# A change to a kernel

A Trainium2 kernel in raw Bass. Each change is traced through the code before it is run; then its result is given, and at the end why.

## The inputs

From the reference program:

~~~python
D_MODEL = 1024
BATCH = 1
SEQ = 256
DEPTH = 1
CTX_LEN = 256
GRID_W = 64
EPS = 1e-6
HG_HEADS = 4
HG_DK = 128
HG_DV = 128
HG_KDIM = HG_HEADS * HG_DK
HG_WIDTH = HG_HEADS * HG_DV
CHUNK = 32
HY_WIDTH = 512
HY_SHORT = 3
HY_EMB = 33
HY_FILTER_HIDDEN = 64
HY_FILTER_SCALE = 0.05
HY_DECAY_TARGET = 1e-2
HY_FAST_PCT = 0.3
HY_SLOW_PCT = 1.5
SPLIT_POINTS = (HG_KDIM, 2 * HG_KDIM, 3 * HG_KDIM, 3 * HG_KDIM + HG_WIDTH,
                3 * HG_KDIM + 2 * HG_WIDTH, 3 * HG_KDIM + 2 * HG_WIDTH + 3 * HY_WIDTH)
IN_WIDTH = 3 * HG_KDIM + 2 * HG_WIDTH + 3 * HY_WIDTH + 2 * D_MODEL
N_GROUPS = 4
EXPERTS_PER_GROUP = 8
TOP_K = 2
D_EXPERT = 512
F32 = jnp.float32
DEPTH_2 = 2
N_RET_HEADS = 4
RET_HEAD_DIM = 128
N_GLA_HEADS = 4
GLA_KEY_DIM = 64
GLA_VAL_DIM = 128
GLA_GATE_RANK = 16
GLA_GATE_NORM = 16.0
D_FF = 4 * D_MODEL
CHUNK_2 = 64
ROPE_BASE = 10000.0
LN2 = 0.6931471805599453
RET_W = N_RET_HEADS * RET_HEAD_DIM
GLA_K = N_GLA_HEADS * GLA_KEY_DIM
MIX_W = RET_W + GLA_V
def setup_inputs(seed=0):
    out = dict(first_inputs(seed))
    for name, value in second_inputs(seed + 1).items():
        if name != "x":
            out[name + "_2"] = value
    return out
def setup_inputs(seed=0):
    import zlib
    import numpy as np
    out = dict(_drawn_inputs(seed))
    spreads = {}
    factors = {'ctx': 8.0,
     'c_ctx': 8.0,
     'ada_b': 3.046,
     'norm1_g': 3.208,
     'hgrn_lb': 4.907,
     'hgrn_norm_g': 6.71,
     'hy_conv_b': 8.0,
     'hy_filt_b1': 3.816,
     'hy_filt_freq1': 5.273,
     'hy_filt_freq2': 6.138,
     'moe_router_g_b': 28.287,
     'moe_router_e_b': 24.729,
     'norm1_g_2': 4.085,
     'gla_gate_b_2': 3.722,
     'gla_norm_g_2': 8.0,
     'norm2_g_2': 4.344,
     'final_g_2': 2.712,
     'norm2_g': 2.979}
    for name, (base, spread) in spreads.items():
        noise = np.random.default_rng([zlib.crc32(name.encode()), seed]).standard_normal(out[name].shape)
        drawn = base * np.exp(spread * noise) if base else spread * noise
        out[name] = jnp.asarray(drawn.astype(out[name].dtype))
    for name, factor in factors.items():
        out[name] = (out[name] * factor).astype(out[name].dtype)
    return out
~~~

## The kernel

This version passes the check below. Parts that the changes do not touch are left out, as marked.

~~~python
from contextlib import ExitStack
import numpy as np
import concourse.bass as bass
from concourse import mybir
F32 = mybir.dt.float32
I32 = mybir.dt.int32
ALU = mybir.AluOpType
ACT = mybir.ActivationFunctionType
AX = mybir.AxisListType
P = 128
D = 1024
KT = D // P
L = 256
TB = L // P
EPS = 1e-6
GRID_W = 64
HG_H, HG_D, HG_C = 4, 128, 32
HY = 512
HYT = HY // P
NG, NE, FE = 4, 8, 512
NX = NG * NE
FT = FE // P
CAP = 64
NR = NG + NX
RT_H = 4
GL_H, GL_K = 4, 64
GL_T = GL_H * GL_K // P
RANK = 16
DFF = 4 * D
LAYERS = 2
IN2 = 3616
RING = 4
VEC = [("ada_b", 48), ("n1", 8), ("n2", 8), ("lb", 16), ("hg_g", 1), ("conv_w", 36), ("conv_b", 12),
# ... lines 34 to 36 left out
VOFF = {}
# ... lines 38 to 41 left out
NVEC = _n
def columns(a):
    a = np.asarray(a)
    return np.ascontiguousarray(a.reshape(-1, P).T)
def tables():
# ... lines 47 to 50 left out
    col = np.tile(np.arange(GRID_W, dtype=f), rows)
    quarter = D // 4
    omega = (f(1.0) / np.power(f(10000.0), np.arange(quarter, dtype=f) / f(quarter))).astype(f)
    def axis_emb(pos):
        a = (pos[:, None] * omega[None, :]).astype(f)
        return np.concatenate([np.sin(a), np.cos(a)], axis=-1)
# ... lines 57 to 59 left out
    ident = np.eye(P, dtype=f)
# ... lines 61 to 112 left out
def build(nc, T, out):
    ctx = ExitStack()
    with ctx:
        def sb(name, shape, dt=F32):
            return ctx.enter_context(nc.sbuf_tensor(name, shape, dt))
        sems = {}
        def S(name):
            if name not in sems:
                sems[name] = ctx.enter_context(nc.semaphore(name))
            return sems[name]
        ring = sb("ring", [P, RING, KT * 512])
        X = sb("X", [P, KT, 2 * L])
        H = sb("H", [P, KT, 2 * L])
        base = sb("base", [P, 2 * P + 2 * L])
        hmask = sb("hmask", [P, 2, P], I32)
        vecs = sb("vecs", [P, NVEC])
        silc = sb("silc", [P, 2, KT, 2])
        mod = sb("mod", [P, 3, 48, 2])
        gsc = sb("gsc", [P, 3, 2, KT, 2])
        RS = sb("RS", [P, 2 * L])
        lbc = sb("lbc", [P, 40])
        npass = sb("npass", [1, 8], I32)
        AR = 26048
        ar = sb("arena", [P, AR])
        ps = [ctx.enter_context(nc.psum_tensor(f"bank{b}", [P, 512], F32))[:, :] for b in range(8)]
        ident, ones = base[:, 0:P], base[:, P:2 * P]
        r32 = [base[:, 2 * P:2 * P + L], base[:, 2 * P + L:2 * P + 2 * L]]
        full = [ctx.enter_context(nc.semaphore(f"full{s}")) for s in range(RING)]
        used = S("ring_used")
        out_sem = S("out_stored")
        def vec(name, a=0, n=1):
            lo = VOFF[name][0] + a
            return vecs[:, lo:lo + n]
        def A(off, n):
            assert off + n <= AR, (off, n)
            return ar[:, off:off + n]
        def A3(off, a, b):
            return A(off, a * b).rearrange("p (a b) -> p a b", a=a)
        ADA1, WIN, MERGE, MOE = 0, 12, 36, 40
        NMOE = 3 * NX
# ... lines 153 to 156 left out
        END = MLP1 + 16
        WIN_ORDER = [1, 0, 3, 2, 4, 5, 6, 7, 8, 9, 10, 11]
        ADA_COLS = 384
        def cols(w, a, n):
            return w[:, bass.ds(a, n)].rearrange("(k p) n -> p k n", p=P)
        def rows(w, a, n):
            return w[bass.ds(a, n), :].rearrange("(k p) n -> p k n", p=P)
        def slot(n):
            return ring[:, n % RING, :]
        def as_cols(n, w=512):
            return slot(n)[:, 0:KT * w].rearrange("p (k n) -> p k n", k=KT)
        def as_rows(n):
            return slot(n).rearrange("p (k n) -> p k n", k=4)
# ... lines 170 to 172 left out
            def load(n, src, dst, loop=None):
                if loop is not None or n >= RING:
                    sp.wait_ge(used, (0 if loop is None else loop) + (n - RING + 1))
                sp.dma_start(dst, src).then_inc(full[n % RING], 16)
# ... lines 177 to 233 left out
        KX, KC = [k[:, :, 0:L] for k in K2], [k[:, :, L:2 * L] for k in K2]
        LX, LC = [k[:, :, 0:L] for k in L2], [k[:, :, L:2 * L] for k in L2]
        HYt = A3(12288, 12, L)
        QM, KM, QD = A3(15360, HG_H, L), A3(16384, HG_H, L), A3(17408, HG_H, L)
        SC = A3(18432, 8, P)
        KEN, KDN = A3(19456, 8, P), A3(20480, 8, P)
        ST = A3(21504, 4, 512)
        KS = A3(23552, 4, 512)
# ... lines 242 to 247 left out
        OS = A3(0, HG_H, L)
        OSQ = A3(1024, HG_H, L)
        ORS = A3(2048, HG_H, L)
        GL = A3(4096, 16, L)
        CV = A3(8192, 12, L)
        UV = A3(11264, HYT, L)
        UN = A3(17408, 2, 512)
        HFW, HINV = A3(15360, 2, 512), A3(16384, 4, L)
        YF = A3(18432, 4, 512)
        UT = A3(20480, 2, 512)
        UF = A3(21504, 4, 512)
        YB = A3(12288, HYT, L)
        MIX = A3(15360, KT, L)
        MT = A3(17408, KT, L)
        HN = A3(0, TB, D)
        WR = A3(2048, KT, NR)
        mtab = A(2400, P + CAP)
        SLT, IOTA = mtab[:, 0:P], mtab[:, P:P + CAP]
        LG = A3(2600, TB, NR)
        RKM = A3(2700, TB, NX + 4)
        CMB = A3(2800, TB, NX + 4)
        SELX = A3(2900, TB, NX)
        RT = A(3000, 1200)
        SG = A3(4300, 4, CAP)
        SGv = SG.rearrange("p (u b) c -> p u b c", u=2)
        SW = A3(4600, 4, P)
        SWv = SW.rearrange("p (u b) c -> p u b c", u=2)
        HG = A(5200, 512)
        SIL = A3(5712, FT, CAP)
        HID = A3(5968, FT, CAP)
        YS = A(6224, D)
        SWT = A(7248, L)
        RQ, RK = A3(0, 4, 512), A3(2048, 4, 512)
        RV, GV = A3(4096, 4, 512), A3(6144, 4, 512)
        YT = A3(8192, 8, 512)
        GQ, GK = A3(12288, 2, 512), A3(13312, 2, 512)
        DT = A(14336, 512)
        GUP = A3(14848, 2, L)
        b2t = A(15360, 3204)
        PERM, RCOS, RSIN = b2t[:, 0:128], b2t[:, 128:384], b2t[:, 384:640]
        EF, EB = b2t[:, 640:1152].rearrange("p (a b) -> p a b", a=2), b2t[:, 1152:1664].rearrange("p (a b) -> p a b", a=2)
        R128 = [b2t[:, 1664:2176], b2t[:, 2176:2688]]
        ROWT = [b2t[:, 2688:2944], b2t[:, 2944:3200]]
        COLT = b2t[:, 3200:3204]
        gmask = A(18564, 256).bitcast(I32).rearrange("p (a b) -> p a b", a=2)
        lgam = A(18820, 24)
        RB = 18848
        Wd = [A3(RB + 2048 * b, 2, L) for b in range(2)]
        RQD = [A3(RB + 512 + 2048 * b, 2, L) for b in range(2)]
        RVD = [A(RB + 1024 + 2048 * b, 512).rearrange("p (d k v) -> p d k v", d=2, k=2) for b in range(2)]
        RKN = [A3(RB + 1536 + 2048 * b, 2, P) for b in range(2)]
        RST = [A3(RB + 1792 + 2048 * b, 2, P) for b in range(2)]
        RSC = [A3(22944 + 512 * b, 2, L) for b in range(2)]
        ROT = A3(23968, 4, L)
        GLg = A3(18848, 2, 512)
        GQM, GKM, GQD = A3(0, 2, 512), A3(1024, 2, 512), A3(2048, 2, 512)
        GKE, GKN = A3(3072, 2, 512), A3(19872, 4, L)
        GST = A(20896, 768).rearrange("p (n t v) -> p n t v", n=3, t=2)
        GSC = A3(21664, 16, P)
        GT1, GT2 = A3(23712, 2, 512), A3(24736, 2, 512)
        OB = A3(0, 4, 512)
        OQ = A3(2048, 4, 512)
        HA = A3(0, 4, 512)
        bars = {"n": 0}
        PHASES = ["filters", "projected", "scan_f", "scan_b", "hyena", "merged", "experts",
                  "l0_in", "l0_ret", "l0_gf", "l0_gb", "l0_out", "l0_mlp", "l1_in", "l1_ret", "l1_gf", "l1_gb", "l1_out", "l1_mlp"]
        def phase_end(eng, name):
            eng.drain().then_inc(S("phase"), 1)
            eng.wait_ge(S("phase"), 4 * (PHASES.index(name) + 1))
        @block.tensor
        def _(pe):
            pend = [False]
            tiles = [0]
            def mm(o, l, r, start=True, stop=True, inc=None):
                ins = nc.tensor.matmul(o, l, r, start=start, stop=stop, skip_group_check=True)
                if inc is not None:
                    ins.then_inc(S(inc), 1)
                elif pend[0]:
                    ins.then_inc(used, 1)
                    pend[0] = False
                return ins
            def tr(o, i, inc=None):
                ins = nc.tensor.transpose(o, i, ident)
                if inc is not None:
                    ins.then_inc(S(inc), 1)
            def flush():
                if pend[0]:
                    pe.drain().then_inc(used, 1)
                    pend[0] = False
            def chunk_in(n, turns=0):
                pe.wait_ge(full[n % RING], 16 * (n // RING + 1) + turns)
            def chunk_used():
                flush()
                pend[0] = True
            def tile_bank(nb=4):
                t = tiles[0]
                tiles[0] += 1
                if t >= 4:
                    pe.wait_ge(S("tile_free"), t - 3)
                return ps[t % 4]
            def stat(call, n=2 * L):
                for k in range(KT):
                    pe.wait_ge(S("squares"), 8 * call + k + 1)
                    mm(ps[6][:, 0:n], ones, H[:, k, 0:n], k == 0, k == KT - 1, "sum_ready" if k == KT - 1 else None)
            def ada(n, bank, c0, ncols=512, turns=0, blk=1, inc=None):
                chunk_in(n, turns)
                w = as_cols(n, ncols)
                nts = ncols // P
                for nt in range(nts):
                    for k in range(KT):
                        mm(ps[bank][:, (c0 + nt) * 2:(c0 + nt) * 2 + 2], w[:, k, nt * P:(nt + 1) * P], silc[:, blk, k, :],
                           k == 0, k == KT - 1, inc=inc if (nt, k) == (nts - 1, KT - 1) else None)
                chunk_used()
            def ada_taken(n, g, bank, ncols=512, turns=0, blk=1):
                pe.wait_ge(S("ada_out"), g + 1)
                ada(n, bank, 0, ncols, turns, blk, "ada_sums")
            def filters(d):
                for tb in range(2):
                    mm(ps[1 + tb], f_h2[0:64, tb * P:(tb + 1) * P], f_w3[0:64, d * 512:(d + 1) * 512], inc="filt_nat" if tb else None)
            def spectrum(d):
                pe.wait_ge(S("filt_dec"), d + 1)
                for ft in range(4):
                    o = ps[(3, 4, 5, 0)[ft]]
                    for tb in range(2):
                        tab = f_fw if d == 0 else f_tab.rearrange("p (a b) -> p a b", a=2)
                        mm(o, tab[:, tb, ft * P:(ft + 1) * P], f_nat[:, tb, :], d == 0 and tb == 0, d == 1 and tb == 1)
            pe.wait_ge(S("silu_c"), 1)
            ada_taken(0, 0, 6, blk=0)
            pe.wait_ge(S("filter_in"), 16 * 5)
            mm(ps[0][0:64, 0:L], f_w1[0:33, :], f_z[0:33, :], inc="filt_mm")
            ada_taken(1, 1, 7, blk=0)
            pe.wait_ge(S("filt_sin"), 1)
            mm(ps[0][0:64, L:2 * L], f_w2[0:64, :], f_h1[0:64, :], inc="filt_mm")
            ada_taken(2, 2, 6, blk=0)
            pe.wait_ge(S("filt_sin"), 2)
            filters(0)
            ada_taken(3, 3, 7, blk=0)
            flush()
            spectrum(0)
            filters(1)
            with pe.Fori(1, 3) as i:
                for u in range(RING):
                    ada_taken(u, i * RING + u, 6 + u % 2, 512, i * 16, blk=0)
                flush()
            spectrum(1)
            pe.drain().then_inc(S("spectrum"), 1)
            phase_end(pe, "filters")
            stat(0)
            pe.wait_ge(S("normed"), 16)
            for j, c in enumerate(WIN_ORDER[:8]):
# ... lines 398 to 411 left out
                            mm(o, H[:, k, tb * P:(tb + 1) * P], as_cols(n)[:, k, :], k == 0, k == KT - 1,
                               "tile_done" if k == KT - 1 else None)
                chunk_used()
                ada(n + 1, 7, j * 4)
            flush()
            pe.drain().then_inc(S("mod_done"), 1)
            phase_end(pe, "projected")
            for b in (4, 5):
                mm(ps[b], SC[:, 0, :], SC[:, 0:4, :], True, False)
# ... lines 421 to 469 left out
            for j in range(8, 12):
# ... lines 471 to 475 left out
                        mm(o[:, 0:L], as_cols(n)[:, k, nt * P:(nt + 1) * P], H[:, k, 0:L], k == 0, k == KT - 1,
                           "tile_done" if k == KT - 1 else None)
                chunk_used()
                ada(n + 1, 7, j * 4)
            flush()
            pe.drain().then_inc(S("mod_done"), 1)
            pe.wait_ge(S("o_inverse"), 1)
            pe.wait_ge(S("hy_in"), 16)
            pe.wait_ge(S("uv_ready"), 1)
# ... lines 485 to 545 left out
            def gather(buf):
                for k in range(KT):
                    for tb in range(TB):
                        mm(ps[4][:, k * CAP:(k + 1) * CAP], HN[:, tb, k * P:(k + 1) * P], SGv[:, buf, tb, :], tb == 0, tb == 1,
                           inc="gathered" if (k, tb) == (7, 1) else None)
# ... lines 551 to 624 left out
            for l, first, mlp in ((0, L0, MLP0), (1, L1, MLP1)):
                W = 2 * L if l == 0 else L
# ... lines 627 to 756 left out
                with pe.Fori(0, 4) as i:
                    n = mlp
                    turns = i * (32 if l == 0 else 16)
                    for u in range(2):
# ... lines 761 to 767 left out
                        n += 1
                        if l == 0:
                            for a in range(2):
                                ada_taken(n, 12 + i * 4 + u * 2 + a, 6 + a, ADA_COLS, turns)
                                n += 1
                        chunk_in(n, turns)
                        pe.wait_ge(S("hid_out"), 32 * l + j * 4 + 4)
                        for nt in range(KT):
                            pe.wait_ge(S("mlp_bank_free"), (64 + 2) * l + j * 8 + nt + 1)
                            for k in range(4):
                                mm(ps[4 + nt % 2][:, 0:W], as_rows(n)[:, k, nt * P:(nt + 1) * P], HA[:, k, 0:W], k == 0, k == 3,
                                   "mlp_mm" if k == 3 else None)
                        chunk_used()
                        n += 1
                    flush()
                if l == 1:
                    stat(ncall, L)
                phase_end(pe, f"l{l}_mlp")
        CALLS = [(0, 0, 2 * L, (0, 1)), (0, 1, L, (0,)), ("fin", 0, L, (0,)), (1, 0, 2 * L, (0, 1)), (1, 1, 2 * L, (0, 1)),
# ... lines 787 to 789 left out
        def _(act):
            A_ = nc.scalar.activation
# ... lines 792 to 794 left out
            def link(ins):
                own[0] += 1
                ins.then_inc(S("act_own"), 1)
                act.wait_ge(S("act_own"), own[0])
            def rsqrt(o, i, n):
                link(A_(o, i, ACT.Ln, scale=1.0 / n, bias=vec("eps")))
                return A_(o, o, ACT.Exp, scale=-0.5)
            def norm(call):
                b, which, N, halves = CALLS[call]
                for k in range(KT):
                    A_(H[:, k, 0:N], X[:, k, 0:N], ACT.Square).then_inc(S("squares"), 1)
                act.wait_ge(S("sum_ready"), call + 1)
                rsqrt(RS[:, 0:N], ps[6][:, 0:N], D).then_inc(S("rms_ready"), 1)
                for k in range(KT):
                    if k % 4 == 0:
                        act.wait_ge(S("scaled"), 2 * call + k // 4 + 1)
                    for s in halves:
                        c = slice(s * L, (s + 1) * L)
                        if isinstance(b, str):
                            A_(X[:, k, c], H[:, k, c], ACT.Copy, scale=vec(b, k)).then_inc(S("normed"), 1)
                        else:
                            A_(H[:, k, c], H[:, k, c], ACT.Identity, scale=gsc[:, b, which, k, s:s + 1],
                               bias=mod[:, b, 24 * which + k, s:s + 1]).then_inc(S("normed"), 1)
                        done[0] += 1
            def tile():
                t = tiles[0]
                tiles[0] += 1
                act.wait_ge(S("tile_done"), t + 1)
                return ps[t % 4]
            def take(o, i, f=ACT.Copy, **kw):
                A_(o, i, f, **kw).then_inc(S("tile_free"), 1)
            act.wait_ge(S("vecs_in"), 16)
            A_(silc[:, 0], vec("c1", 0, 16).rearrange("p (s k) -> p k s", s=2), ACT.Silu)
            A_(silc[:, 1], vec("c2", 0, 16).rearrange("p (s k) -> p k s", s=2), ACT.Silu).then_inc(S("silu_c"), 1)
            for i, h in enumerate((f_h1, f_h2)):
                act.wait_ge(S("filt_arg"), i + 1)
                A_(h[0:64, :], f_t[0:64, :], ACT.Sin).then_inc(S("filt_sin"), 1)
            act.wait_ge(S("spectrum"), 1)
            for ft in range(4):
                A_(KS[:, ft, :], ps[(3, 4, 5, 0)[ft]][:, :], ACT.Copy)
            act.wait_ge(S("lb_arg"), 1)
# ... lines 836 to 839 left out
            def gate_log(d):
                act.wait_ge(S("lb_ready"), 1)
                for h in range(HG_H):
                    i = A_(L2[d][:, h, :], L2[d][:, h, :], ACT.Ln, scale=lbc[:, 32 + 4 * d + h:33 + 4 * d + h],
                           bias=lbc[:, 24 + 4 * d + h:25 + 4 * d + h])
                i.then_inc(S("lf_ready"), 1)
            def scan_exps(d):
                act.wait_ge(S("ctx_arg"), d + 1)
                A_(KM, KM, ACT.Exp).then_inc(S("ctx_exp"), 1)
                act.wait_ge(S("hg_arg"), d + 1)
                A_(KM, QM, ACT.Exp, scale=-1.0)
                A_(QM, QM, ACT.Exp)
                A_(QD, QD, ACT.Exp).then_inc(S("hg_exp"), 1)
                act.wait_ge(S("ke_ready"), d + 1)
                A_(QD, LX[d], ACT.Exp)
                end = HG_C - 1 if d == 0 else 0
                A_(et[:, 0:32].rearrange("p (h c) -> p h c", h=4), LX[d].rearrange("p h (c k) -> p h c k", k=HG_C)[:, :, :, end], ACT.Exp)\
                    .then_inc(S("hg_exp2"), 1)
            for j, c in enumerate(WIN_ORDER[:8]):
# ... lines 859 to 873 left out
                    d = c - 1
                    act.wait_ge(S("tile_free"), tiles[0])
                    gate_log(d)
                if c == 4:
                    scan_exps(0)
            phase_end(act, "projected")
            for d in range(2):
# ... lines 881 to 896 left out
            i.then_inc(S("o_inverse"), 1)
            for nt in range(16):
                take(GL[:, nt, :], tile()[:, 0:L], ACT.Sigmoid)
            for tb in range(2):
                act.wait_ge(S("un_turned"), tb + 1)
                A_(UN[:, tb, :], ps[4 + tb][:, :], ACT.Copy).then_inc(S("un_ready"), 1)
            phase_end(act, "hyena")
            phase_end(act, "merged")
            norm(1)
            for b in range(4):
                act.wait_ge(S("h_turned"), b + 1)
                A_(HN[:, b // 2, (b % 2) * 512:(b % 2 + 1) * 512], ps[b][:, :], ACT.Copy).then_inc(S("h_natural"), 1)
            for i in range(2):
                act.wait_ge(S("rt_arg"), i + 1)
# ... lines 911 to 942 left out
            for l in range(LAYERS):
                W = 2 * L if l == 0 else L
# ... lines 945 to 976 left out
                def head_exps(h):
                    c = l * RT_H + h
                    act.wait_ge(S("r_arg"), c + 1)
                    A_(Wd[h % 2], Wd[h % 2], ACT.Exp)
                    A_(RQD[h % 2], RQD[h % 2], ACT.Exp).then_inc(S("r_exp"), 1)
# ... lines 982 to 1038 left out
                            A_(HA[:, nt, 0:W], ps[nt][:, 0:W], ACT.Relu).then_inc(S("hid_relu"), 1)
                            act.wait_ge(S("hid_relu"), n)
                            A_(HA[:, nt, 0:W], HA[:, nt, 0:W], ACT.Square).then_inc(S("hid_out"), 1)
                if l == 1:
                    act.wait_ge(S("mlp_bank_free"), 66 * 2)
                    norm(ncall)
                phase_end(act, f"l{l}_mlp")
        @block.gpsimd
        def _(pool):
            G = nc.gpsimd
            def bring(dst, src, sem):
                pool.dma_start(dst, src).then_inc(S(sem), 16)
            tall = lambda a: a.rearrange("(k p) n -> p k n", p=P)
            bring(vecs[:, :], T["vecs"], "vecs_in")
            bring(A(15360, 4096), T["hy"], "filter_in")
            bring(f_z[0:33, :], T["hy_z"], "filter_in")
            bring(f_w1[0:33, :], T["hy_filt_w1"], "filter_in")
            bring(f_w2[0:64, :], T["hy_filt_w2"], "filter_in")
            bring(f_w3[0:64, :], T["hy_filt_w3"], "filter_in")
            bring(X[:, :, 0:L], tall(T["x"]), "x_in")
            bring(X[:, :, L:2 * L], tall(T["ctx"]), "x_in")
            bring(A3(0, KT, L), tall(T["pos"]), "x_in")
            bring(base[:, :], T["base"], "x_in")
            bring(hmask[:, :, :], T["hg_mask"].rearrange("p (a b) -> p a b", a=2), "x_in")
            for name in ("filters", "projected", "scan_f", "scan_b"):
                phase_end(pool, name)
# ... lines 1065 to 1079 left out
        def _(dve):
            V = nc.vector
            own = [0]
            def link(ins):
                own[0] += 1
                ins.then_inc(S("dve_own"), 1)
                dve.wait_ge(S("dve_own"), own[0])
            def bc(ap, shape):
                return ap.broadcast_to(shape)
            def take_mod(b, lo, hi, n):
                dve.wait_ge(S("mod_done"), n)
                name, off = (("ada_b", 0), ("ada_b2", 0), ("ada_b2", 48))[b]
                link(V.tensor_tensor(mod[:, b, lo:hi, :], ps[7][:, 2 * lo:2 * hi].rearrange("p (a b) -> p a b", b=2),
                                     bc(vec(name, off + lo, hi - lo).unsqueeze(2), [P, hi - lo, 2]), ALU.add))
            def take_chunk(b, g, bank, c0, ncols):
                dve.wait_ge(S("ada_sums"), g + 1)
                m = ncols // P
                lo = VOFF["ada_b" if b == 0 else "ada_b2"][0] + (48 if b == 2 else 0)
                V.tensor_tensor(mod[:, b, bass.ds(c0, m), :], ps[bank][:, 0:2 * m].rearrange("p (a b) -> p a b", b=2),
                                bc(vecs[:, bass.ds(c0 + lo, m)].unsqueeze(2), [P, m, 2]), ALU.add).then_inc(S("ada_out"), 1)
            def gains(b):
                for w in range(2):
                    g = vec(("n1", "n1_2", "n1_2")[b] if w == 0 else ("n2", "n2_2", "n2_2")[b], 8 if b == 2 else 0, 8)
                    link(V.scalar_tensor_tensor(gsc[:, b, w], mod[:, b, 24 * w + 8:24 * w + 16, :], 1.0,
                                                bc(g.unsqueeze(2), [P, KT, 2]), ALU.add, ALU.mult))
            def norm(call):
                N = CALLS[call][2]
                dve.wait_ge(S("rms_ready"), call + 1)
                for a in range(2):
                    V.tensor_tensor(H[:, 4 * a:4 * a + 4, 0:N], X[:, 4 * a:4 * a + 4, 0:N],
                                    bc(RS[:, 0:N].unsqueeze(1), [P, 4, N]), ALU.mult).then_inc(S("scaled"), 1)
            def two(ap):
                return ap.rearrange("p (a b) -> p a b", a=2)
            dve.wait_ge(S("vecs_in"), 16)
            link(V.tensor_tensor(lbc[:, 0:8], vec("lb", 0, 8), vec("lb", 8, 8), ALU.max))
            V.tensor_tensor(lbc[:, 8:16], vec("lb", 0, 8), lbc[:, 0:8], ALU.subtract)
            V.tensor_tensor(lbc[:, 16:24], vec("lb", 8, 8), lbc[:, 0:8], ALU.subtract).then_inc(S("lb_arg"), 1)
            for k in range(2):
                dve.drain().then_inc(S("ada_out"), 1)
            TWO_PI, ROUND = 2 * np.pi, 12582912.0
            HI = 6.28125
            for i in range(2):
                take_chunk(0, i, 6 + i, 4 * i, 512)
                dve.wait_ge(S("filt_mm"), i + 1)
                a, k = f_t[0:64, :], f_nat[0:64, 0, 0:L]
                if i:
# ... lines 1126 to 1130 left out
                link(V.scalar_tensor_tensor(a, k, -HI, a, ALU.mult, ALU.add))
                link(V.scalar_tensor_tensor(a, k, -(TWO_PI - HI), a, ALU.mult, ALU.add))
                V.tensor_scalar(a, a, 3.1415925, -3.1415925, ALU.min, ALU.max).then_inc(S("filt_arg"), 1)
            take_chunk(0, 2, 6, 8, 512)
            for d in range(2):
                dve.wait_ge(S("filt_nat"), d + 1)
                for tb in range(2):
                    i = V.tensor_tensor(f_nat[:, tb, :], f_dec[:, tb, :], ps[1 + tb][:, :], ALU.mult)
                i.then_inc(S("filt_dec"), 1)
                if d == 0:
                    take_chunk(0, 3, 7, 12, 512)
            with dve.Fori(1, 3) as i:
                for u in range(RING):
                    take_chunk(0, i * RING + u, 6 + u % 2, (i * RING + u) * 4, 512)
            dve.wait_ge(S("x_in"), 16 * 5)
            V.tensor_tensor(X[:, :, 0:L], X[:, :, 0:L], A3(0, KT, L), ALU.add).then_inc(S("x_pos"), 1)
            dve.wait_ge(S("lb_exp"), 1)
            link(V.tensor_tensor(lbc[:, 0:8], lbc[:, 8:16], lbc[:, 16:24], ALU.add))
            link(V.reciprocal(lbc[:, 0:8], lbc[:, 0:8]))
            link(V.tensor_tensor(lbc[:, 24:32], lbc[:, 8:16], lbc[:, 0:8], ALU.mult))
            V.tensor_scalar(lbc[:, 32:40], lbc[:, 24:32], -1.0, 1.0, ALU.mult, ALU.add).then_inc(S("lb_ready"), 1)
            dve.wait_ge(S("ada_out"), 14)
            gains(0)
            phase_end(dve, "filters")
            dve.drain().then_inc(S("x_ready"), 1)
            norm(0)
            def scan_prep(d):
                dve.wait_ge(S("lf_ready"), d + 1)
                for h in range(HG_H):
                    V.tensor_scalar(K2[d][:, h, :], K2[d][:, h, :], lbc[:, 32 + 4 * d + h:33 + 4 * d + h], None, ALU.mult)
                one = bc(ones[:, 0:1], [P, L])
                for h in range(HG_H):
                    lc, o, lx = LC[d][:, h, :], KM[:, h, :], LX[d][:, h, :]
                    if d == 0:
                        V.tensor_tensor_scan(o[:, ::-1], one, lc[:, ::-1], 0.0, ALU.mult, ALU.add)
                        i = V.tensor_tensor_scan(lx, r32[0], lx, 0.0, ALU.mult, ALU.add)
                    else:
                        V.tensor_tensor_scan(o, one, lc, 0.0, ALU.mult, ALU.add)
                        i = V.tensor_tensor_scan(lx[:, ::-1], r32[1][:, ::-1], lx[:, ::-1], 0.0, ALU.mult, ALU.add)
                link(i)
                V.tensor_tensor(KM, KM, LC[d], ALU.subtract).then_inc(S("ctx_arg"), 1)
                v = lambda a: a.rearrange("p h (c k) -> p h c k", k=HG_C)
                mid, end = (16, 31) if d == 0 else (15, 0)
                for h in range(HG_H):
                    B = LX[d][:, h, :].rearrange("p (c k) -> p c k", k=HG_C)
                    m = bc(B[:, :, mid:mid + 1], [P, 8, HG_C])
                    e = bc(B[:, :, end:end + 1], [P, 8, HG_C])
                    V.tensor_tensor(QM[:, h, :].rearrange("p (c k) -> p c k", k=HG_C), B, m, ALU.subtract)
                    i = V.tensor_tensor(QD[:, h, :].rearrange("p (c k) -> p c k", k=HG_C), e, B, ALU.subtract)
                link(i)
                dve.wait_ge(S("ctx_exp"), d + 1)
                V.tensor_tensor(KC[d], KC[d], KM, ALU.mult).then_inc(S("kd_ready"), 1)
                dve.wait_ge(S("kd_ready"), d + 1)
                dve.drain().then_inc(S("hg_arg"), 1)
                dve.wait_ge(S("hg_exp"), d + 1)
                V.tensor_tensor(KM, KM, KX[d], ALU.mult)
                V.tensor_tensor(QM, QM, Qt, ALU.mult).then_inc(S("qm_ready"), 1)
                dve.wait_ge(S("qm_ready"), d + 1)
                V.tensor_tensor(KX[d], KX[d], QD, ALU.mult).then_inc(S("ke_ready"), 1)
                dve.wait_ge(S("hg_exp2"), d + 1)
                link(V.tensor_tensor(QD, QD, Qt, ALU.mult))
            scan_prep(0)
            link(V.memset(SC, 0.0))
            take_mod(1, 0, 32, 1)
            phase_end(dve, "projected")
            for d in range(2):
                if d == 1:
# ... lines 1198 to 1213 left out
                    link(V.tensor_tensor(o, s, bc(e, [P, 4, P]), ALU.mult))
                    V.tensor_tensor(o, o, ps[ch % 4][:, :].rearrange("p (h v) -> p h v", h=4), ALU.add).then_inc(S("states_out"), 1)
                phase_end(dve, "scan_f" if d == 0 else "scan_b")
            for i in range(12):
                link(V.tensor_scalar(CV[:, i, :], HYt[:, i, :], vec("conv_w", 12 + i), vec("conv_b", i), ALU.mult, ALU.add))
                link(V.scalar_tensor_tensor(CV[:, i, 1:L], HYt[:, i, 0:L - 1], vec("conv_w", i), CV[:, i, 1:L], ALU.mult, ALU.add))
                link(V.scalar_tensor_tensor(CV[:, i, 0:L - 1], HYt[:, i, 1:L], vec("conv_w", 24 + i), CV[:, i, 0:L - 1], ALU.mult, ALU.add))
            V.tensor_tensor(UV, CV[:, 0:4, :], CV[:, 4:8, :], ALU.mult).then_inc(S("uv_ready"), 1)
            dve.wait_ge(S("o_inverse"), 1)
            link(V.tensor_tensor(OS, OS, ORS, ALU.mult))
            link(V.scalar_tensor_tensor(OS, OS, vec("hg_g"), Gt, ALU.mult, ALU.mult))
            take_mod(1, 32, 48, 2)
            gains(1)
            dve.wait_ge(S("u_spec"), 1)
            for f in range(2):
# ... lines 1229 to 1262 left out
            def r3(off, n):
                return RT[:, off:off + 2 * n].rearrange("p (a b) -> p a b", a=2)
            def onehot_of_max(x, n, mx, cum, oh):
                link(V.tensor_reduce(mx, x, AX.X, ALU.max))
                link(V.tensor_tensor(oh, x, bc(mx, [P, TB, n]), ALU.is_equal))
                for b in range(TB):
                    i = V.tensor_tensor_scan(cum[:, b, :], bc(ones[:, 0:1], [P, n]), oh[:, b, :], 0.0, ALU.mult, ALU.add)
                link(i)
                link(V.scalar_tensor_tensor(oh, cum, 1.0, oh, ALU.is_equal, ALU.mult))
# ... lines 1272 to 1319 left out
            def onehots(e, buf, pair, half, sem, also=None):
                for tb in range(TB):
                    i = V.tensor_scalar(SGv[:, buf, tb, :], IOTA, RKM[:, tb, bass.ds(e, 1)], None, ALU.is_equal)
                i.then_inc(S(sem), 1)
                for tb in range(TB):
                    i = V.tensor_scalar(SWv[:, pair, tb, half * CAP:(half + 1) * CAP], IOTA, RKM[:, tb, bass.ds(e, 1)],
                                        CMB[:, tb, bass.ds(e, 1)], ALU.is_equal, ALU.mult)
                if also:
                    i.then_inc(S(also), 1)
# ... lines 1329 to 1363 left out
            for l in range(LAYERS):
                W = 2 * L if l == 0 else L
# ... lines 1366 to 1417 left out
                for d in range(2):
# ... lines 1419 to 1448 left out
                    for n in range(3):
                        dve.wait_ge(S("g_update"), 3 * g + max(n + 1, 2))
                        U = ps[4 + n // 2][:, (n % 2) * L:(n % 2 + 1) * L].rearrange("p (t v) -> p t v", t=2)
# ... lines 1452 to 1465 left out
                def add(t, o, gate):
                    for s in range(W // L):
                        i = V.scalar_tensor_tensor(X[:, t, s * L:(s + 1) * L], o[:, s * L:(s + 1) * L], mod[:, 1 + l, gate + t, s:s + 1],
                                                   X[:, t, s * L:(s + 1) * L], ALU.mult, ALU.add)
                    return i
# ... lines 1471 to 1475 left out
                for k in range(2):
                    dve.drain().then_inc(S("mlp_bank_free"), 1)
                phase_end(dve, f"l{l}_out")
                with dve.Fori(0, 4) as i:
                    for u in range(2):
                        if l == 0:
                            for a in range(2):
                                c = i * 4 + u * 2 + a
                                take_chunk(2, 12 + c, 6 + a, c * 3, ADA_COLS)
                        for t in range(KT):
                            dve.wait_ge(S("mlp_mm"), 64 * l + (i * 2 + u) * 8 + t + 1)
                            add(t, ps[4 + t % 2], 40).then_inc(S("mlp_bank_free"), 1)
                if l == 0:
                    dve.wait_ge(S("ada_out"), 14 + 16)
                    gains(2)
                else:
                    norm(ncall)
                    dve.wait_ge(S("normed"), 96)
                    dve.drain().then_inc(S("result_ready"), 1)
                phase_end(dve, f"l{l}_mlp")
_OUTS = [((1, L, D), "float32")]
def kernel(**inputs):
    import concourse.bacc as _bacc
    from concourse.bass_utils import run_bass_kernel_spmd as _run
    I = {k: np.asarray(v) for k, v in inputs.items()}
# ... lines 1501 to 1516 left out
    def pad(*vs):
        a = np.zeros((P, len(vs)), np.float32)
        for n, v in enumerate(vs):
            a[0:v.size, n] = v.reshape(-1)
        return a
    def spread(v):
        return np.broadcast_to(v.reshape(1, -1), (P, v.size))
# ... lines 1524 to 1537 left out
    T = {}
    feed = {}
    for name, a in arrays.items():
        feed["in_" + name] = a
        T[name] = nc.dram_tensor("in_" + name, a.shape, mybir.dt.from_np(a.dtype), kind="ExternalInput").ap()
    out = nc.dram_tensor("out_0", (D, L), F32, kind="ExternalOutput").ap()
# ... lines 1544 to 1547 left out
~~~

## The check

Each version is built for the chip and then run in the instruction-level simulator with its race detector on. The run must end, and the outputs must be finite and agree with the reference within bounds. A version can fail by a data race, a semaphore race, a deadlock, NaN or inf, wrong values, a read of memory that it has not written, or a refusal by the build. The simulator fills memory that was never written with NaN and refuses most reads of bytes that still belong to an earlier tile.

## Change 1, to the kernel above

~~~diff
--- before.py
+++ after.py
@@ -132,7 +132,8 @@
         RS = sb("RS", [P, 2 * L])
         lbc = sb("lbc", [P, 40])
         npass = sb("npass", [1, 8], I32)
-        AR = 26048
+        mrow = [sb("mod_rows", [2, 512])[:, :], RS[0:2, :]]
+        AR = 25600
         ar = sb("arena", [P, AR])
         ps = [ctx.enter_context(nc.psum_tensor(f"bank{b}", [P, 512], F32))[:, :] for b in range(8)]
         ident, ones = base[:, 0:P], base[:, P:2 * P]
@@ -304,7 +305,7 @@
         GKE, GKN = A3(3072, 2, 512), A3(19872, 4, L)
         GST = A(20896, 768).rearrange("p (n t v) -> p n t v", n=3, t=2)
         GSC = A3(21664, 16, P)
-        GT1, GT2 = A3(23712, 2, 512), A3(24736, 2, 512)
+        GT1, GT2 = A3(23712, 2, 512), A3(4096, 2, 512)
         OB = A3(0, 4, 512)
         OQ = A3(2048, 4, 512)
         HA = A3(0, 4, 512)
@@ -349,18 +350,20 @@
                 for k in range(KT):
                     pe.wait_ge(S("squares"), 8 * call + k + 1)
                     mm(ps[6][:, 0:n], ones, H[:, k, 0:n], k == 0, k == KT - 1, "sum_ready" if k == KT - 1 else None)
-            def ada(n, bank, c0, ncols=512, turns=0, blk=1, inc=None):
+            def ada(n, g, par, ncols=512, turns=0, blk=1):
+                o = ps[6 + par]
                 chunk_in(n, turns)
-                w = as_cols(n, ncols)
-                nts = ncols // P
-                for nt in range(nts):
-                    for k in range(KT):
-                        mm(ps[bank][:, (c0 + nt) * 2:(c0 + nt) * 2 + 2], w[:, k, nt * P:(nt + 1) * P], silc[:, blk, k, :],
-                           k == 0, k == KT - 1, inc=inc if (nt, k) == (nts - 1, KT - 1) else None)
+                pe.wait_ge(S("ada_out"), g + 1)
+                for k in range(KT):
+                    mm(o[0:2, 0:ncols], silc[:, blk, k, :], as_cols(n, ncols)[:, k, :], k == 0, k == KT - 1,
+                       inc="ada_rows" if k == KT - 1 else None)
                 chunk_used()
-            def ada_taken(n, g, bank, ncols=512, turns=0, blk=1):
-                pe.wait_ge(S("ada_out"), g + 1)
-                ada(n, bank, 0, ncols, turns, blk, "ada_sums")
+            def ada_turn(g, par, ncols=512):
+                pe.wait_ge(S("ada_rows_out"), g + 1)
+                m = ncols // P
+                for t in range(m):
+                    mm(ps[6 + par][:, 2 * t:2 * t + 2], mrow[par][:, t * P:(t + 1) * P], ident[0:2, 0:2],
+                       inc="ada_turned" if t == m - 1 else None)
             def filters(d):
                 for tb in range(2):
                     mm(ps[1 + tb], f_h2[0:64, tb * P:(tb + 1) * P], f_w3[0:64, d * 512:(d + 1) * 512], inc="filt_nat" if tb else None)
@@ -372,23 +375,31 @@
                         tab = f_fw if d == 0 else f_tab.rearrange("p (a b) -> p a b", a=2)
                         mm(o, tab[:, tb, ft * P:(ft + 1) * P], f_nat[:, tb, :], d == 0 and tb == 0, d == 1 and tb == 1)
             pe.wait_ge(S("silu_c"), 1)
-            ada_taken(0, 0, 6, blk=0)
+            ada(0, 0, 0, blk=0)
             pe.wait_ge(S("filter_in"), 16 * 5)
             mm(ps[0][0:64, 0:L], f_w1[0:33, :], f_z[0:33, :], inc="filt_mm")
-            ada_taken(1, 1, 7, blk=0)
+            ada(1, 1, 1, blk=0)
+            pe.wait_ge(S("base_in"), 16)
+            ada_turn(0, 0)
             pe.wait_ge(S("filt_sin"), 1)
             mm(ps[0][0:64, L:2 * L], f_w2[0:64, :], f_h1[0:64, :], inc="filt_mm")
-            ada_taken(2, 2, 6, blk=0)
+            ada(2, 2, 0, blk=0)
+            ada_turn(1, 1)
             pe.wait_ge(S("filt_sin"), 2)
             filters(0)
-            ada_taken(3, 3, 7, blk=0)
+            ada(3, 3, 1, blk=0)
+            ada_turn(2, 0)
             flush()
             spectrum(0)
             filters(1)
+            ada_turn(3, 1)
             with pe.Fori(1, 3) as i:
                 for u in range(RING):
-                    ada_taken(u, i * RING + u, 6 + u % 2, 512, i * 16, blk=0)
+                    ada(u, i * RING + u, u % 2, 512, i * 16, blk=0)
+                    if u:
+                        ada_turn(i * RING + u - 1, (u - 1) % 2)
                 flush()
+                ada_turn(i * RING + 3, 1)
             spectrum(1)
             pe.drain().then_inc(S("spectrum"), 1)
             phase_end(pe, "filters")
@@ -412,9 +423,11 @@
                             mm(o, H[:, k, tb * P:(tb + 1) * P], as_cols(n)[:, k, :], k == 0, k == KT - 1,
                                "tile_done" if k == KT - 1 else None)
                 chunk_used()
-                ada(n + 1, 7, j * 4)
+                if j:
+                    ada_turn(12 + j - 1, (j - 1) % 2)
+                ada(n + 1, 12 + j, j % 2)
             flush()
-            pe.drain().then_inc(S("mod_done"), 1)
+            ada_turn(12 + 7, 1)
             phase_end(pe, "projected")
             for b in (4, 5):
                 mm(ps[b], SC[:, 0, :], SC[:, 0:4, :], True, False)
@@ -476,9 +489,11 @@
                         mm(o[:, 0:L], as_cols(n)[:, k, nt * P:(nt + 1) * P], H[:, k, 0:L], k == 0, k == KT - 1,
                            "tile_done" if k == KT - 1 else None)
                 chunk_used()
-                ada(n + 1, 7, j * 4)
+                if j > 8:
+                    ada_turn(12 + j - 1, (j - 1) % 2)
+                ada(n + 1, 12 + j, j % 2)
             flush()
-            pe.drain().then_inc(S("mod_done"), 1)
+            ada_turn(12 + 11, 1)
             pe.wait_ge(S("o_inverse"), 1)
             pe.wait_ge(S("hy_in"), 16)
             pe.wait_ge(S("uv_ready"), 1)
@@ -768,8 +783,9 @@
                         n += 1
                         if l == 0:
                             for a in range(2):
-                                ada_taken(n, 12 + i * 4 + u * 2 + a, 6 + a, ADA_COLS, turns)
+                                ada(n, 24 + i * 4 + u * 2 + a, a, ADA_COLS, turns)
                                 n += 1
+                            ada_turn(24 + i * 4 + u * 2, 0, ADA_COLS)
                         chunk_in(n, turns)
                         pe.wait_ge(S("hid_out"), 32 * l + j * 4 + 4)
                         for nt in range(KT):
@@ -779,6 +795,8 @@
                                    "mlp_mm" if k == 3 else None)
                         chunk_used()
                         n += 1
+                        if l == 0:
+                            ada_turn(24 + i * 4 + u * 2 + 1, 1, ADA_COLS)
                     flush()
                 if l == 1:
                     stat(ncall, L)
@@ -823,12 +841,21 @@
                 return ps[t % 4]
             def take(o, i, f=ACT.Copy, **kw):
                 A_(o, i, f, **kw).then_inc(S("tile_free"), 1)
+            def ada_rows(g, par, ncols=512):
+                act.wait_ge(S("ada_rows"), g + 1)
+                A_(mrow[par][:, 0:ncols], ps[6 + par][0:2, 0:ncols], ACT.Copy).then_inc(S("ada_rows_out"), 1)
             act.wait_ge(S("vecs_in"), 16)
             A_(silc[:, 0], vec("c1", 0, 16).rearrange("p (s k) -> p k s", s=2), ACT.Silu)
             A_(silc[:, 1], vec("c2", 0, 16).rearrange("p (s k) -> p k s", s=2), ACT.Silu).then_inc(S("silu_c"), 1)
             for i, h in enumerate((f_h1, f_h2)):
+                ada_rows(i, i)
                 act.wait_ge(S("filt_arg"), i + 1)
                 A_(h[0:64, :], f_t[0:64, :], ACT.Sin).then_inc(S("filt_sin"), 1)
+            ada_rows(2, 0)
+            ada_rows(3, 1)
+            with act.Fori(1, 3) as i:
+                for u in range(RING):
+                    ada_rows(i * RING + u, u % 2)
             act.wait_ge(S("spectrum"), 1)
             for ft in range(4):
                 A_(KS[:, ft, :], ps[(3, 4, 5, 0)[ft]][:, :], ACT.Copy)
@@ -874,6 +901,7 @@
                     d = c - 1
                     act.wait_ge(S("tile_free"), tiles[0])
                     gate_log(d)
+                ada_rows(12 + j, j % 2)
                 if c == 4:
                     scan_exps(0)
             phase_end(act, "projected")
@@ -897,6 +925,8 @@
             i.then_inc(S("o_inverse"), 1)
             for nt in range(16):
                 take(GL[:, nt, :], tile()[:, 0:L], ACT.Sigmoid)
+                if nt % 4 == 3:
+                    ada_rows(20 + nt // 4, (nt // 4) % 2)
             for tb in range(2):
                 act.wait_ge(S("un_turned"), tb + 1)
                 A_(UN[:, tb, :], ps[4 + tb][:, :], ACT.Copy).then_inc(S("un_ready"), 1)
@@ -1039,6 +1069,9 @@
                             A_(HA[:, nt, 0:W], ps[nt][:, 0:W], ACT.Relu).then_inc(S("hid_relu"), 1)
                             act.wait_ge(S("hid_relu"), n)
                             A_(HA[:, nt, 0:W], HA[:, nt, 0:W], ACT.Square).then_inc(S("hid_out"), 1)
+                        if l == 0:
+                            for a in range(2):
+                                ada_rows(24 + i * 4 + u * 2 + a, a, ADA_COLS)
                 if l == 1:
                     act.wait_ge(S("mlp_bank_free"), 66 * 2)
                     norm(ncall)
@@ -1050,6 +1083,7 @@
                 pool.dma_start(dst, src).then_inc(S(sem), 16)
             tall = lambda a: a.rearrange("(k p) n -> p k n", p=P)
             bring(vecs[:, :], T["vecs"], "vecs_in")
+            bring(base[:, :], T["base"], "base_in")
             bring(A(15360, 4096), T["hy"], "filter_in")
             bring(f_z[0:33, :], T["hy_z"], "filter_in")
             bring(f_w1[0:33, :], T["hy_filt_w1"], "filter_in")
@@ -1058,7 +1092,6 @@
             bring(X[:, :, 0:L], tall(T["x"]), "x_in")
             bring(X[:, :, L:2 * L], tall(T["ctx"]), "x_in")
             bring(A3(0, KT, L), tall(T["pos"]), "x_in")
-            bring(base[:, :], T["base"], "x_in")
             bring(hmask[:, :, :], T["hg_mask"].rearrange("p (a b) -> p a b", a=2), "x_in")
             for name in ("filters", "projected", "scan_f", "scan_b"):
                 phase_end(pool, name)
@@ -1086,16 +1119,11 @@
                 dve.wait_ge(S("dve_own"), own[0])
             def bc(ap, shape):
                 return ap.broadcast_to(shape)
-            def take_mod(b, lo, hi, n):
-                dve.wait_ge(S("mod_done"), n)
-                name, off = (("ada_b", 0), ("ada_b2", 0), ("ada_b2", 48))[b]
-                link(V.tensor_tensor(mod[:, b, lo:hi, :], ps[7][:, 2 * lo:2 * hi].rearrange("p (a b) -> p a b", b=2),
-                                     bc(vec(name, off + lo, hi - lo).unsqueeze(2), [P, hi - lo, 2]), ALU.add))
-            def take_chunk(b, g, bank, c0, ncols):
-                dve.wait_ge(S("ada_sums"), g + 1)
+            def take_chunk(b, g, par, c0, ncols=512):
+                dve.wait_ge(S("ada_turned"), g + 1)
                 m = ncols // P
                 lo = VOFF["ada_b" if b == 0 else "ada_b2"][0] + (48 if b == 2 else 0)
-                V.tensor_tensor(mod[:, b, bass.ds(c0, m), :], ps[bank][:, 0:2 * m].rearrange("p (a b) -> p a b", b=2),
+                V.tensor_tensor(mod[:, b, bass.ds(c0, m), :], ps[6 + par][:, 0:2 * m].rearrange("p (a b) -> p a b", b=2),
                                 bc(vecs[:, bass.ds(c0 + lo, m)].unsqueeze(2), [P, m, 2]), ALU.add).then_inc(S("ada_out"), 1)
             def gains(b):
                 for w in range(2):
@@ -1119,7 +1147,6 @@
             TWO_PI, ROUND = 2 * np.pi, 12582912.0
             HI = 6.28125
             for i in range(2):
-                take_chunk(0, i, 6 + i, 4 * i, 512)
                 dve.wait_ge(S("filt_mm"), i + 1)
                 a, k = f_t[0:64, :], f_nat[0:64, 0, 0:L]
                 if i:
@@ -1131,18 +1158,18 @@
                 link(V.scalar_tensor_tensor(a, k, -HI, a, ALU.mult, ALU.add))
                 link(V.scalar_tensor_tensor(a, k, -(TWO_PI - HI), a, ALU.mult, ALU.add))
                 V.tensor_scalar(a, a, 3.1415925, -3.1415925, ALU.min, ALU.max).then_inc(S("filt_arg"), 1)
-            take_chunk(0, 2, 6, 8, 512)
+                take_chunk(0, i, i, 4 * i)
             for d in range(2):
                 dve.wait_ge(S("filt_nat"), d + 1)
                 for tb in range(2):
                     i = V.tensor_tensor(f_nat[:, tb, :], f_dec[:, tb, :], ps[1 + tb][:, :], ALU.mult)
                 i.then_inc(S("filt_dec"), 1)
-                if d == 0:
-                    take_chunk(0, 3, 7, 12, 512)
+                take_chunk(0, 2 + d, d, 8 + 4 * d)
             with dve.Fori(1, 3) as i:
                 for u in range(RING):
-                    take_chunk(0, i * RING + u, 6 + u % 2, (i * RING + u) * 4, 512)
-            dve.wait_ge(S("x_in"), 16 * 5)
+                    take_chunk(0, i * RING + u, u % 2, (i * RING + u) * 4)
+            dve.wait_ge(S("x_in"), 16 * 4)
+            dve.wait_ge(S("base_in"), 16)
             V.tensor_tensor(X[:, :, 0:L], X[:, :, 0:L], A3(0, KT, L), ALU.add).then_inc(S("x_pos"), 1)
             dve.wait_ge(S("lb_exp"), 1)
             link(V.tensor_tensor(lbc[:, 0:8], lbc[:, 8:16], lbc[:, 16:24], ALU.add))
@@ -1189,9 +1216,12 @@
                 V.tensor_tensor(KX[d], KX[d], QD, ALU.mult).then_inc(S("ke_ready"), 1)
                 dve.wait_ge(S("hg_exp2"), d + 1)
                 link(V.tensor_tensor(QD, QD, Qt, ALU.mult))
+            for j in range(4):
+                take_chunk(1, 12 + j, j % 2, 4 * j)
             scan_prep(0)
             link(V.memset(SC, 0.0))
-            take_mod(1, 0, 32, 1)
+            for j in range(4, 8):
+                take_chunk(1, 12 + j, j % 2, 4 * j)
             phase_end(dve, "projected")
             for d in range(2):
                 if d == 1:
@@ -1214,6 +1244,8 @@
                     link(V.tensor_tensor(o, s, bc(e, [P, 4, P]), ALU.mult))
                     V.tensor_tensor(o, o, ps[ch % 4][:, :].rearrange("p (h v) -> p h v", h=4), ALU.add).then_inc(S("states_out"), 1)
                 phase_end(dve, "scan_f" if d == 0 else "scan_b")
+            for j in range(8, 12):
+                take_chunk(1, 12 + j, j % 2, 4 * j)
             for i in range(12):
                 link(V.tensor_scalar(CV[:, i, :], HYt[:, i, :], vec("conv_w", 12 + i), vec("conv_b", i), ALU.mult, ALU.add))
                 link(V.scalar_tensor_tensor(CV[:, i, 1:L], HYt[:, i, 0:L - 1], vec("conv_w", i), CV[:, i, 1:L], ALU.mult, ALU.add))
@@ -1222,7 +1254,7 @@
             dve.wait_ge(S("o_inverse"), 1)
             link(V.tensor_tensor(OS, OS, ORS, ALU.mult))
             link(V.scalar_tensor_tensor(OS, OS, vec("hg_g"), Gt, ALU.mult, ALU.mult))
-            take_mod(1, 32, 48, 2)
+            dve.wait_ge(S("ada_out"), 2 + 24)
             gains(1)
             dve.wait_ge(S("u_spec"), 1)
             for f in range(2):
@@ -1479,14 +1511,15 @@
                 with dve.Fori(0, 4) as i:
                     for u in range(2):
                         if l == 0:
-                            for a in range(2):
-                                c = i * 4 + u * 2 + a
-                                take_chunk(2, 12 + c, 6 + a, c * 3, ADA_COLS)
+                            c = i * 4 + u * 2
+                            take_chunk(2, 24 + c, 0, c * 3, ADA_COLS)
                         for t in range(KT):
                             dve.wait_ge(S("mlp_mm"), 64 * l + (i * 2 + u) * 8 + t + 1)
                             add(t, ps[4 + t % 2], 40).then_inc(S("mlp_bank_free"), 1)
+                        if l == 0:
+                            take_chunk(2, 24 + c + 1, 1, (c + 1) * 3, ADA_COLS)
                 if l == 0:
-                    dve.wait_ge(S("ada_out"), 14 + 16)
+                    dve.wait_ge(S("ada_out"), 2 + 40)
                     gains(2)
                 else:
                     norm(ncall)
~~~

### Trace

1. Hunks in order:
 - Setup: `mrow` is a new 2 KiB row buffer plus `RS[0:2, :]`; `AR` goes from 26048 to 25600.
 - `GT2` moves to arena 4096..5120.
 - PE: `ada` forms [2, ncols] rows in bank 6+par; `ada_turn` turns them into columns of that bank. Semaphores are `ada_out`, `ada_rows`, `ada_rows_out`, `ada_turned`.
 - PE call sites: filters, projected, hyena, layer-0 MLP; `mod_done` goes.
 - ACT: `ada_rows` in the same four places.
 - Pool: `base` loads early under `base_in`.
 - DVE: `take_mod` goes, `take_chunk` waits on `ada_turned`; waits become `x_in` 64, `base_in` 16, `ada_out` 26 and 42.

2. Are the operands legal? `silc[:, blk, k, :]` is [128, 2] and the weights are [128, 512], so the output is [2, 512], exactly one bank. The turn uses `mrow` [2, 128] and `ident[0:2, 0:2]`, giving [128, 2]. All start at partition 0 and are fp32. The turn's starts clear bits over the bank, not data, as the Trainium skill's PSUM page states, so four two-column groups survive side by side. The eight-step sum is closed before any turn.

3. Does it fit? Bytes per partition: ring 65536, X and H 32768, base 3072, hmask 1024, silc 128, mod 1152, gsc 384, RS 2048, lbc 160, npass 32, arena 102400, mod_rows 2048. The sum is 210752. The SBUF page gives about 208 KiB, or about 212,800 bytes, leaving about 2,000 for `vecs` and for `et`, whose allocation is left out. `NVEC` is partly left out; its printed entries sum to 129, and the other names used point to some 300 columns. The net growth is 2048 − 1792 = 256 bytes. It should fit.

4. Do arena views exceed 25600? The largest printed are `ROT`, ending 24992, and `GT1`, ending 24736. `GT2` used to end at 25760 and has moved. Some views are left out.

5. Does new `GT2` hit live data? `RV` spans 4096..6144, `GKE` ends at 4096, and `GV` begins at 6144. `RV` belongs to retention. `GT1` already overlies `RSC[1]` (23456..23968), and `GQM` to `GKE` overlie `RQ` and `RK`, so this group lives after retention, whose `l0_ret` phase end drains all four engines. `GT2`'s uses are left out.

6. The `ada_out` count: DVE puts in 2 before any take. `ada(g)` waits for g+1, meaning takes 0..g−2, so the bank's previous user is finished. Take g−2 follows turn g−2, which was the last reader of `mrow[par]`, and ACT rewrites that buffer only after `ada_rows` g+1. Bank and row reuse are both closed by this one wait. Phase totals are 14, 26 and 42, matching the waits.

7. Filters by hand. PE: ada 0, filter mm 1, ada 1, turn 0. ACT copies row 0 before waiting for `filt_arg`. DVE forms argument 1 from `filt_mm` 1, then takes 0. PE gets `filt_sin` 1, issues mm 2, ada 2 (`ada_out` 3, take 0 done), then turn 1, for which ACT copied row 1 before argument 2. DVE forms argument 2, then takes 1. Ada 3 needs take 1. Turn 2 follows ACT's row copy; `filt_dec` 1 precedes take 2 on DVE; spectrum and filters(1) follow, then turn 3 and take 3. In the loop at i=1: ada 4 needs take 2, ada 5 take 3, turn 4, through turn 7; at i=2 ada 8 needs take 6, and it ends with turn 11. No cycle appears.

8. Does `used` keep its count? A turn's first mm carries no `inc`, so it may discharge `pend`; the chunk's matmuls precede it, and the TensorE page says matmuls complete in program order. Inside the Fori, `flush` precedes the last turn, so `pend` is False at both ends. In the MLP the closing turn discharges the second-weight chunk, and `flush` finds nothing. One increment per chunk remains.

9. Projected: could take 16, after `scan_prep(0)`, block PE? j=6 runs ada 18, needing `ada_out` 19, take 16. `scan_prep(0)` needs `scan_exps(0)`, issued by ACT at c=4, j=4, after `ada_rows(16)`. Ada 16 needs take 14, whose turn is at j=3. Take 15 needs turn 15, at j=4 before ada 16, fed by ACT's j=3 copy. DVE thus enters `scan_prep` without later PE work, meets ACT, and then takes 16. Turn 16 at j=5 uses a row copied before the exps. It drains; at the end turn 19 precedes the phase end.

10. `RS` as a row buffer: ACT's `norm(0)` waits for both `scaled` increments, so DVE has read `RS` before `ada_rows(13, 1)` overwrites two partitions. Later norms write `RS` on ACT after phase ends that drain PE past its turns. In the MLP the preceding norm has likewise waited.

11. Bank 6 in projected: `stat(0)` sums there, and PE waits for `normed` 16, after ACT's read. In hyena, bank 6 is newly written by ada 20 and 22. The head norm's banks lie in left-out PE lines before j=8 and left-out ACT lines before `o_inverse`, so whether bank 6 is among them cannot be settled.

12. Hyena: DVE now takes 20..23 before the convolutions. Turns 20..23 need PE tiles and ACT copies only; PE's `uv_ready` wait comes after turn 23. ACT copies row 20 after four tiles. The late convolution hurts only time.

13. Layer-0 MLP, first trip: ada 24 and 25 need 25 and 26 against 26 present. ACT copies both rows after its four hidden tiles; turn 24, take 24, eight adds, turn 25, take 25. Next, ada 26 needs take 24 and ada 27 take 25. Last: ada 39 needs 40, take 37; the total reaches 42 for `gains(2)`.

14. Who writes `base` before reads? Pool's `base_in` is awaited by PE before the first `ident` use and by DVE before `r32` and `ones`. Four loads remain on `x_in`, matching 64. Other printed lines hold no wait on 80.

15. No fault follows from the printed lines. The riskiest new access is ACT's write of `RS[0:2]` between norms, closed by `act.wait_ge(S("scaled"), 2 * call + k // 4 + 1)` and the phase drains. The remaining doubt is bank 6 during hyena and the unseen `GT2` uses. The forecast is that the version would pass.

Verdict before the run: it passes the check (chance of passing: 80 in 100).

### Result

The version passed the check.

## Why change 1 passed

A near version deadlocked:

~~~text
DeadlockException: Deadlock detected!
simulate(): machine quiescent with 50 timeline(s) still parked — deadlock:
  core 0 I-128: parked on SemWait { wait: SyncWait { sync_type: semaphore, id: 104, ant_name: Some("ring_used"), wait_mode: sem_ge_imm, wait_value: Some(22), wait_reg: None }, receive_overhead_ns: 0 }
  core 0 I-4284: parked on SemWait { wait: SyncWait { sync_type: semaphore, id: 115, ant_name: Some("ada_rows"), wait_mode: sem_ge_imm, wait_value: Some(17), wait_reg: None }, receive_overhead_ns: 8 }
[cut]
~~~

From that version to this one:

~~~diff
--- before.py
+++ after.py
@@ -1217,9 +1217,9 @@
                 dve.wait_ge(S("hg_exp2"), d + 1)
                 link(V.tensor_tensor(QD, QD, Qt, ALU.mult))
-            for j in range(2):
-                take_chunk(1, 12 + j, j, 4 * j)
+            for j in range(4):
+                take_chunk(1, 12 + j, j % 2, 4 * j)
             scan_prep(0)
             link(V.memset(SC, 0.0))
-            for j in range(2, 8):
+            for j in range(4, 8):
                 take_chunk(1, 12 + j, j % 2, 4 * j)
             phase_end(dve, "projected")
~~~

The tightest place is the `projected` phase, where `scan_prep(0)` makes DVE wait for ACT. The order before it is `for j in range(4):` with `take_chunk(1, 12 + j, j % 2, 4 * j)`, so takes 12 to 15 come first and `ada_out` reaches 2 + 16 = 18. At j=4, `ada(n + 1, 12 + j, j % 2)` is g = 16 and waits for 17. ACT's `ada_rows(12 + j, j % 2)` then waits for `ada_rows` 17, and only after it comes `scan_exps(0)`, which DVE awaits. Take 14 therefore must precede `scan_prep(0)`.

The near version had `range(2)` there: takes 12 and 13, `ada_out` 16. PE waits for 17, ACT for `ada_rows` 17 (the message's second parked wait), and DVE sits in `scan_prep(0)` waiting for ACT's exponentials, so it never reaches take 14. The `ring_used` wait of 22 is likely the loader stalled behind PE's unreleased chunk.

In the passing order take 15 is safe too: turn 15 precedes ada 16 on PE and its row was copied at j=3. Take 16, first wanted by ada 18, can follow. The rule is from the code: `pe.wait_ge(S("ada_out"), g + 1)` over the two increments put in at the start.

The trace in hindsight. The forecast was right. Step 9 decided it: ada 16 needs take 14, and DVE enters `scan_prep` with takes 12 to 15 done, so ACT reaches the exponentials.

Step 12 is false where it says "Turns 20..23 need PE tiles and ACT copies only": turn 22 follows ada 22, whose wait for `ada_out` 23 needs take 20, and turn 23 needs take 21. DVE issues those takes before the convolutions, so the conclusion stands.

Step 4 is false where it calls `ROT`, ending 24992, the largest printed view: `KS = A3(23552, 4, 512)` ends at 23552 + 2048 = 25600, exactly the new `AR`. It still fits, with no column to spare.

Step 15 names the `RS[0:2]` write as riskiest; the near run shows the take order was the fragile place. Steps 3, 4, 5 and 11 leaned on left-out lines (`NVEC`, other views, `GT2` uses, bank 6). The pass settles those doubts for this check only, not for a chip.

To carry over. When a two-buffer handoff between engines is threaded through an existing phase, count, at each point where the consuming engine blocks on another engine, how many takes the producer already needs before that other engine can reach its signal.
